# First pair of the first MLP layer: weight combinations built ahead on GpSimd, and the activation pieces and residual transposes rescheduled around them

A Trainium2 kernel in Tile, reviewed for correctness before it was run.

## The reference

~~~python
import math
import jax, jax.numpy as jnp
from jax import lax
import numpy as np
D_MODEL = 2048
BATCH = 1
SEQ = 512
DEPTH = 1
CHUNK = 64
N_MIXERS = 4
CONV_KERNEL = 31
LN_EPS = 1e-5
RWKV_HEAD_DIM = 64
RWKV_HEADS = D_MODEL // RWKV_HEAD_DIM
DECAY_LORA = 96
AAA_LORA = 96
GATE_LORA = 256
GN_EPS = 64e-5
SHORT_KERNEL = 3
FOX_HEAD_DIM = 128
FOX_HEADS = D_MODEL // FOX_HEAD_DIM
Q_BLOCK = 128
D_FF = 4 * D_MODEL
RMS_EPS = 1e-6
kernel_name = "hybrid_conformer_rwkv7_shortconv_fox_trunk"
def _n_layers_of(m):
    return (DEPTH - m + N_MIXERS - 1) // N_MIXERS
def rmsnorm(x, g):
    xf = x.astype(jnp.float32)
    y = xf * lax.rsqrt(jnp.mean(xf * xf, axis=-1, keepdims=True) + RMS_EPS)
    return (y * g.astype(jnp.float32)).astype(x.dtype)
def layernorm(x, g, b):
    xf = x.astype(jnp.float32)
    mu = jnp.mean(xf, axis=-1, keepdims=True)
    var = jnp.mean(jnp.square(xf - mu), axis=-1, keepdims=True)
    y = (xf - mu) * lax.rsqrt(var + LN_EPS)
    return (y * g.astype(jnp.float32) + b.astype(jnp.float32)).astype(x.dtype)
def causal_dwconv(x, w):
    K = w.shape[0]
    return lax.conv_general_dilated(
        x, w[:, None, :].astype(x.dtype), window_strides=(1,), padding=[(K - 1, 0)],
        dimension_numbers=('NWC', 'WIO', 'NWC'), feature_group_count=x.shape[-1])
def conformer_conv(h, w_in, b_in, dw, dw_b, ln_g, ln_b, w_out, b_out):
    u = h @ w_in + b_in
    val, gate = jnp.split(u, 2, axis=-1)
    u = val * jax.nn.sigmoid(gate)
    u = causal_dwconv(u, dw) + dw_b
    u = jax.nn.silu(layernorm(u, ln_g, ln_b))
    return u @ w_out + b_out
def rwkv7_time_mix(h, mu, w_rkv, w0, w1, w2, a0, a1, a2, g1, g2, k_k, k_a, r_k, gn_g, gn_b, w_o):
    B, T, D = h.shape
    H, N = RWKV_HEADS, RWKV_HEAD_DIM
    f32 = jnp.float32
    xx = jnp.pad(h, ((0, 0), (1, 0), (0, 0)))[:, :T] - h
    xr, xw, xk, xv, xa, xg = (h + xx * mu[i] for i in range(6))
    r = xr @ w_rkv[0]
    k = xk @ w_rkv[1]
    v = xv @ w_rkv[2]
    w = -jax.nn.softplus(-(w0 + jnp.tanh(xw @ w1) @ w2).astype(f32)) - 0.5
    a = jax.nn.sigmoid(a0 + (xa @ a1) @ a2)
    g = jax.nn.sigmoid(xg @ g1) @ g2
    kk = (k * k_k).astype(f32).reshape(B, T, H, N)
    kk = kk / jnp.maximum(jnp.sqrt(jnp.sum(kk * kk, axis=-1, keepdims=True)), 1e-12)
    k = k * (1 + (a - 1) * k_a)
    def heads(t):
        return t.astype(f32).reshape(B, T, H, N)
    r_h, k_h, v_h, a_h = heads(r), heads(k), heads(v), heads(a)
    decay = jnp.exp(-jnp.exp(w)).reshape(B, T, H, N)
    def to_chunks(t):
        return t.transpose(1, 0, 2, 3).reshape(T // CHUNK, CHUNK, B, H, N)
    xs = tuple(to_chunks(t) for t in (r_h, decay, k_h, v_h, -kk, kk * a_h))
    def frame_step(S, inp):
        r_t, w_t, k_t, v_t, a_t, b_t = inp
        sa = jnp.einsum('bhij,bhj->bhi', S, a_t)
        S = S * w_t[:, :, None, :] + sa[..., None] * b_t[:, :, None, :] + v_t[..., None] * k_t[:, :, None, :]
        y = jnp.einsum('bhij,bhj->bhi', S, r_t)
        return S, y
    def chunk_step(S, chunk):
        return lax.scan(frame_step, S, chunk)
    S0 = jnp.zeros((B, H, N, N), f32)
    _, y = lax.scan(chunk_step, S0, xs)
    y = y.reshape(T, B, H, N).transpose(1, 0, 2, 3)
    mean = jnp.mean(y, axis=-1, keepdims=True)
    var = jnp.mean(jnp.square(y - mean), axis=-1, keepdims=True)
    y = ((y - mean) * lax.rsqrt(var + GN_EPS)).reshape(B, T, D) * gn_g.astype(f32) + gn_b.astype(f32)
    bonus = (jnp.sum(r_h * k_h * r_k.astype(f32), axis=-1, keepdims=True) * v_h).reshape(B, T, D)
    y = (y + bonus).astype(h.dtype)
    return (y * g) @ w_o
def short_conv(h, w_in, conv_w, w_out):
    u = h @ w_in
    gate_b, gate_c, hv = jnp.split(u, 3, axis=-1)
    z = causal_dwconv(gate_c * hv, conv_w)
    return (gate_b * z) @ w_out
def fox_attention(h, w_qkvf, b_f, w_o):
    B, T, D = h.shape
    H, Dh = FOX_HEADS, FOX_HEAD_DIM
    f32 = jnp.float32
    u = h @ w_qkvf
    def heads(t):
        return t.reshape(B, T, H, Dh).transpose(0, 2, 1, 3)
    q, k, v = heads(u[..., :D]), heads(u[..., D:2 * D]), heads(u[..., 2 * D:3 * D])
    log_f = jax.nn.log_sigmoid((u[..., 3 * D:] + b_f).astype(f32))
    c = jnp.cumsum(log_f, axis=1).transpose(0, 2, 1)
    scale = 1.0 / math.sqrt(Dh)
    outs = []
    for blk in range(T // Q_BLOCK):
        q0 = blk * Q_BLOCK
        q1 = q0 + Q_BLOCK
        s = jnp.einsum('bhqd,bhkd->bhqk', q[:, :, q0:q1], k[:, :, :q1]).astype(f32) * scale
        s = s + c[:, :, q0:q1, None] - c[:, :, None, :q1]
        mask = (q0 + jnp.arange(Q_BLOCK))[:, None] >= jnp.arange(q1)[None, :]
        s = jnp.where(mask, s, -jnp.inf)
        p = jax.nn.softmax(s, axis=-1).astype(v.dtype)
        outs.append(jnp.einsum('bhqk,bhkd->bhqd', p, v[:, :, :q1]))
    o = jnp.concatenate(outs, axis=2).transpose(0, 2, 1, 3).reshape(B, T, D)
    return o @ w_o
def sq_relu_mlp(h, w1, w2):
    return jnp.square(jax.nn.relu(h @ w1)) @ w2
def setup_inputs(seed: int = 0) -> dict:
    key = jax.random.key(seed)
    ks = iter(jax.random.split(key, 48))
    D = D_MODEL
    nA, nB, nC, nD = (_n_layers_of(m) for m in range(N_MIXERS))
    H, N = RWKV_HEADS, RWKV_HEAD_DIM
    def nrm(shape, scale):
        return jax.random.normal(next(ks), shape, jnp.float32) * scale
    def gain(shape):
        return 1.0 + nrm(shape, 0.02)
    inp = {}
    inp["x"] = nrm((BATCH, SEQ, D), 1.0)
    inp["norm1_g"] = gain((DEPTH, D))
    inp["norm2_g"] = gain((DEPTH, D))
    inp["mlp_w1"] = nrm((DEPTH, D, D_FF), D ** -0.5)
    inp["mlp_w2"] = nrm((DEPTH, D_FF, D), D_FF ** -0.5)
    inp["cc_w_in"] = nrm((nA, D, 2 * D), D ** -0.5)
    inp["cc_b_in"] = nrm((nA, 2 * D), 0.02)
    inp["cc_dw"] = nrm((nA, CONV_KERNEL, D), CONV_KERNEL ** -0.5)
    inp["cc_dw_b"] = nrm((nA, D), 0.02)
    inp["cc_ln_g"] = gain((nA, D))
    inp["cc_ln_b"] = nrm((nA, D), 0.02)
    inp["cc_w_out"] = nrm((nA, D, D), D ** -0.5)
    inp["cc_b_out"] = nrm((nA, D), 0.02)
    inp["rw_mu"] = jax.random.uniform(next(ks), (nB, 6, D), jnp.float32)
    inp["rw_w_rkv"] = nrm((nB, 3, D, D), D ** -0.5)
    inp["rw_w0"] = jax.random.uniform(next(ks), (nB, D), jnp.float32, -6.0, -1.0)
    inp["rw_w1"] = nrm((nB, D, DECAY_LORA), D ** -0.5)
    inp["rw_w2"] = nrm((nB, DECAY_LORA, D), 0.5 * DECAY_LORA ** -0.5)
    inp["rw_a0"] = nrm((nB, D), 0.02)
    inp["rw_a1"] = nrm((nB, D, AAA_LORA), D ** -0.5)
    inp["rw_a2"] = nrm((nB, AAA_LORA, D), AAA_LORA ** -0.5)
    inp["rw_g1"] = nrm((nB, D, GATE_LORA), D ** -0.5)
    inp["rw_g2"] = nrm((nB, GATE_LORA, D), GATE_LORA ** -0.5)
    inp["rw_k_k"] = 0.85 + nrm((nB, D), 0.1)
    inp["rw_k_a"] = 1.0 + nrm((nB, D), 0.1)
    inp["rw_r_k"] = nrm((nB, H, N), 0.1)
    inp["rw_gn_g"] = gain((nB, D))
    inp["rw_gn_b"] = nrm((nB, D), 0.02)
    inp["rw_w_o"] = nrm((nB, D, D), D ** -0.5)
    inp["sc_w_in"] = nrm((nC, D, 3 * D), D ** -0.5)
    inp["sc_conv_w"] = nrm((nC, SHORT_KERNEL, D), SHORT_KERNEL ** -0.5)
    inp["sc_w_out"] = nrm((nC, D, D), D ** -0.5)
    w_qkv = nrm((nD, D, 3 * D), D ** -0.5)
    w_f = nrm((nD, D, FOX_HEADS), 0.1 * D ** -0.5)
    inp["fx_w_qkvf"] = jnp.concatenate([w_qkv, w_f], axis=-1)
    inp["fx_b_f"] = jax.random.uniform(next(ks), (nD, FOX_HEADS), jnp.float32, 1.0, 5.0)
    inp["fx_w_o"] = nrm((nD, D, D), D ** -0.5)
    inp["final_g"] = gain((D,))
    return inp
def reference(x, norm1_g, norm2_g, mlp_w1, mlp_w2,
              cc_w_in, cc_b_in, cc_dw, cc_dw_b, cc_ln_g, cc_ln_b, cc_w_out, cc_b_out,
              rw_mu, rw_w_rkv, rw_w0, rw_w1, rw_w2, rw_a0, rw_a1, rw_a2, rw_g1, rw_g2,
              rw_k_k, rw_k_a, rw_r_k, rw_gn_g, rw_gn_b, rw_w_o,
              sc_w_in, sc_conv_w, sc_w_out,
              fx_w_qkvf, fx_b_f, fx_w_o, final_g):
    for i in range(DEPTH):
        m, j = i % N_MIXERS, i // N_MIXERS
        h = rmsnorm(x, norm1_g[i])
        if m == 0:
            y = conformer_conv(h, cc_w_in[j], cc_b_in[j], cc_dw[j], cc_dw_b[j],
                               cc_ln_g[j], cc_ln_b[j], cc_w_out[j], cc_b_out[j])
        elif m == 1:
            y = rwkv7_time_mix(h, rw_mu[j], rw_w_rkv[j], rw_w0[j], rw_w1[j], rw_w2[j],
                               rw_a0[j], rw_a1[j], rw_a2[j], rw_g1[j], rw_g2[j],
                               rw_k_k[j], rw_k_a[j], rw_r_k[j], rw_gn_g[j], rw_gn_b[j], rw_w_o[j])
        elif m == 2:
            y = short_conv(h, sc_w_in[j], sc_conv_w[j], sc_w_out[j])
        else:
            y = fox_attention(h, fx_w_qkvf[j], fx_b_f[j], fx_w_o[j])
        x = x + y
        x = x + sq_relu_mlp(rmsnorm(x, norm2_g[i]), mlp_w1[i], mlp_w2[i])
    return rmsnorm(x, final_g)
_drawn_inputs = setup_inputs
def setup_inputs(seed=0):
    import zlib
    import numpy as np
    out = dict(_drawn_inputs(seed))
    spreads = {}
    factors = {'norm1_g': 4.382,
     'norm2_g': 3.318,
     'cc_b_in': 4.415,
     'cc_ln_g': 4.163,
     'cc_ln_b': 5.001,
     'cc_b_out': 3.082,
     'final_g': 8.082,
     'cc_dw_b': 6.826}
    for name, (base, spread) in spreads.items():
        noise = np.random.default_rng([zlib.crc32(name.encode()), seed]).standard_normal(out[name].shape)
        drawn = base * np.exp(spread * noise) if base else spread * noise
        out[name] = __import__('jax').numpy.asarray(drawn.astype(out[name].dtype))
    for name, factor in factors.items():
        out[name] = (out[name] * factor).astype(out[name].dtype)
    return out
~~~

## The kernel before

This version passed the check below.

Parts that the change does not touch are left out, as marked.

~~~python
from contextlib import ExitStack
import numpy as np
import concourse.bacc as bacc
import concourse.bass as bass
import concourse.tile as tile
from concourse import mybir
from concourse._compat import with_exitstack
from concourse.bass_utils import run_bass_kernel_spmd
from concourse.masks import make_identity
F32 = mybir.dt.float32
F32R = mybir.dt.float32r
AF = mybir.ActivationFunctionType
ALU = mybir.AluOpType
PSUM = bass.MemoryType.PSUM
P = 128
T = 512
D = 2048
FF = 8192
NT = D // P
NTOK = T // P
KC = 31
LN_EPS = 1e-5
RMS_EPS = 1e-6
GROUP = 8
NG = FF // P // GROUP
POOL_TAPS = 6
FILL = 120
LAST_POOL = 8
PE_TAPS = (16, 16)
ACT_TAPS = (7, 3)
GATE_A = 15
GATE_B = 5
B_STEPS = (3, 2)
B_ACT = (1, 1)
B_PE = (3, 6)
B_SUMS = (11, 13, 14)
B_DONE = 11
B_FROM = (3, 2)
C_EMIT = (3,)
AHEAD_OUT = (7, 9, 10, 11)
FIRST_POOL = 7
STAT_AT = 13
ROW_AT = 3
SQ_AT = (10, 12, 14, 15)
SQ_DVE = ()
LO_W0 = "vvvvvvgg"
LO_A = "ggggvvgggvvvgvgg"
LO_B = "gvgvgvgvgvgvgvgv"
LO_C = "vvvg"
BLOCKS = ("11", "12", "21", "22")
LOADS = {"P1": ("11",), "P2": ("21",), "P3": (), "P4": (), "P5": ("12",), "P6": ("22",), "P7": ()}
ORDER = [("P1", 0), ("P5", 0), ("P2", 0), ("P1", 1), ("P5", 1), ("P2", 1), ("P6", 0), ("P6", 1), ("P3", 0), ("P7", 0),
         ("P7", 1), ("P3", 1), ("P4", 0), ("P4", 1)]
FIRST = ("P1", "P5", "P6", "P2", "P7", "P3", "P4")
LEFT = {"P1": 0, "P4": 1, "P2": 2, "P5": 3, "P6": 4, "P7": 5, "P3": 6}
FORE = 1024
BANK = {"P1": "X", "P6": "X", "P7": "X", "P4": "X", "P5": "Y", "P3": "Y", "P2": "Z"}
READS = {"P1": "11", "P6": "12", "P7": "22", "P4": "21", "P5": "22", "P3": "12", "P2": "11"}
OPENS = ("P1", "P5", "P2")
LO_POOL = ("P2",)
SLOTS = 7
FETCH = ((0, 2), (0, 6), (0, 10), (1, 12))
V_G1, V_G2, V_BV, V_BG, V_DWB, V_LNG, V_LNB, V_BOUT = (16 * i for i in range(8))
V_DW = 128
V_END = V_DW + KC * NT
HT = T // 2
@with_exitstack
def trunk(ctx: ExitStack, tc: tile.TileContext, xT, x2d, vec, fg, w_in, w_out, w1s, w2s, w2b, out):
    nc = tc.nc
    const = ctx.enter_context(tc.tile_pool(name="const", bufs=1))
    tmp = ctx.enter_context(tc.tile_pool(name="tmp", bufs=10))
    eps_rms = const.tile([P, 1], F32, name="eps_rms")
    root0 = const.tile([P, 1], F32, name="root0")
    shift = const.tile([P, T], F32, name="shift")
    big = ctx.enter_context(tc.tile_pool(name="big", bufs=8))
    wts = ctx.enter_context(tc.tile_pool(name="wts", bufs=4))
    left = ExitStack()
    sides = left.enter_context(tc.tile_pool(name="sides", bufs=16))
    ctx.enter_context(tc.tile_pool(name="fill", bufs=1, side="right")).tile([P, FILL], F32, name="fill")
    right = ExitStack()
    early = right.enter_context(tc.tile_pool(name="early", bufs=1, side="right"))
    gone = ExitStack()
    fore = gone.enter_context(tc.tile_pool(name="fore", bufs=1, side="right"))
    dram = ctx.enter_context(tc.tile_pool(name="dram", bufs=1, space=bass.MemoryType.DRAM))
    psm = ctx.enter_context(tc.tile_pool(name="psm", bufs=6, space=PSUM))
    psx = ctx.enter_context(tc.tile_pool(name="psx", bufs=2, space=PSUM))
    def bank(tag="mm"):
        return (psm if tag == "mm" else psx).tile([P, 512], F32, tag=tag, name=tag)
    def engine(letter):
        return nc.vector if letter == "v" else nc.gpsimd
    class Plain:
        def __init__(self, src, eng):
            self.src, self.eng = src, eng
        def load(self):
            pass
        def sum(self):
            pass
        def make(self, hi, lo, cut=None):
            raw = wts.tile([P, 1024], F32, tag="raw", name="raw", bufs=4)
            if self.eng is None:
                nc.sync.dma_start(out=raw, in_=self.src)
                nc.scalar.copy(out=hi, in_=raw)
                for sl in (slice(0, 512), slice(512, 1024)):
                    st = bank("ax")
                    nc.scalar.copy(out=st, in_=hi[:, sl].bitcast(F32))
                    nc.vector.tensor_tensor(out=lo[:, sl], in0=raw[:, sl], in1=st, op=ALU.subtract)
                return
            for sl in (slice(0, cut), slice(cut, 1024)) if cut else (slice(0, 1024),):
                nc.sync.dma_start(out=raw[:, sl], in_=self.src[:, sl])
                nc.scalar.copy(out=hi[:, sl], in_=raw[:, sl])
                (nc.vector if sl.stop == cut else self.eng).tensor_tensor(out=lo[:, sl], in0=raw[:, sl], in1=hi[:, sl].bitcast(F32), op=ALU.subtract)
    class Lead(Plain):
        raw = None
        def load(self):
            if self.raw is None:
                self.raw = wts.tile([P, 1024], F32, tag="raw", name="raw", bufs=4)
                nc.sync.dma_start(out=self.raw, in_=self.src)
        def make(self, hi, lo):
            nc.scalar.copy(out=hi, in_=self.raw)
            self.eng.tensor_tensor(out=lo, in0=self.raw, in1=hi.bitcast(F32), op=ALU.subtract)
    class Sums:
        def __init__(self, src):
            self.src = src
            self.raw = {}
        def buffer(self, b):
            pool, tag, n = (wts, "raw", 4) if b in ("22", "5") else (big, "rb", 8)
            return pool.tile([P, 1024], F32, tag=tag, name=f"b{b}", bufs=n)
        def get(self, b, hs):
            if (b, hs) not in self.raw:
                self.raw[b, hs] = t = self.buffer(b)
                nc.sync.dma_start(out=t, in_=self.src[BLOCKS.index(b), hs])
            return self.raw[b, hs]
    class Factor:
        def __init__(self, sums, product, hs):
            self.sums, self.product, self.hs = sums, product, hs
        def load(self):
            for b in LOADS[self.product]:
                self.sums.get(b, self.hs)
        def sum(self):
            raw, hs = self.sums.raw, self.hs
            def less(to, x, y):
                nc.gpsimd.tensor_tensor(out=raw[to, hs], in0=raw[x, hs], in1=raw[y, hs], op=ALU.subtract)
                return raw[to, hs]
            if self.product == "P1":
                self.s = raw["11", hs]
            elif self.product == "P2":
                self.s = raw["21", hs]
            elif self.product == "P3":
                self.s = raw["22", hs]
            elif self.product == "P5":
                raw["5", hs] = self.sums.buffer("5")
                self.s = less("5", "12", "11")
            elif self.product == "P6":
                self.s = less("11", "22", "5")
            elif self.product == "P7":
                self.s = less("12", "22", "12")
            else:
                self.s = less("21", "21", "11")
        def make(self, hi, lo):
            nc.scalar.copy(out=hi, in_=self.s)
            if self.product in LO_POOL:
                nc.gpsimd.tensor_tensor(out=lo, in0=self.s, in1=hi.bitcast(F32), op=ALU.subtract)
                return
            for sl in (slice(0, 512), slice(512, 1024)):
                st = bank("ax")
                nc.scalar.copy(out=st, in_=hi[:, sl].bitcast(F32))
                nc.vector.tensor_tensor(out=lo[:, sl], in0=self.s[:, sl], in1=st, op=ALU.subtract)
    class Early:
        def __init__(self, src, raw, product):
            self.src, self.raw, self.product = src, raw, product
        def load(self):
            for b in {"P1": ("11", "12"), "P5": ("22",), "P6": ("21",)}.get(self.product, ()):
                if b not in self.raw:
                    pool, tag, n = (wts, "raw", 4) if b[0] == "1" else (big, "rb", 8)
                    self.raw[b] = t = pool.tile([P, 1024], F32, tag=tag, name=f"b{b}", bufs=n)
                    nc.sync.dma_start(out=t, in_=self.src[BLOCKS.index(b)])
        def sum(self):
            pass
        def make(self, hi, lo):
            raw = self.raw
            halves = (slice(0, 512), slice(512, 1024))
            def block(b):
                nc.scalar.copy(out=hi, in_=raw[b])
                nc.gpsimd.tensor_tensor(out=lo, in0=raw[b], in1=hi.bitcast(F32), op=ALU.subtract)
            def summed(x):
                for i, sl in enumerate(halves):
                    nc.scalar.copy(out=hi[:, sl], in_=work[x][i])
                    nc.vector.tensor_tensor(out=lo[:, sl], in0=work[x][i], in1=hi[:, sl].bitcast(F32), op=ALU.subtract)
            def less(to, x, y):
                for i, sl in enumerate(halves):
                    a, b = (work[z][i] if z in work else raw[z][:, sl] for z in (x, y))
                    nc.vector.tensor_tensor(out=work[to][i], in0=a, in1=b, op=ALU.subtract)
            if self.product == "P1":
                block("11")
                for i, sl in enumerate(halves):
                    nc.scalar.copy(out=work["A"][i], in_=raw["12"][:, sl])
                less("B", "A", "11")
            elif self.product == "P5":
                summed("B")
                less("A", "22", "B")
            elif self.product == "P6":
                summed("A")
            elif self.product == "P2":
                block("21")
                less("B", "A", "11")
            elif self.product == "P7":
                summed("B")
            elif self.product == "P3":
                block("22")
                less("A", "21", "A")
            else:
                summed("A")
    class Stream:
        AHEAD = 4
        LOAD = 3
        SUM = 0
        def __init__(self, items):
            self.items = items
            self.made = []
            self.summed = 0
        def emit(self, cut=None):
            i = len(self.made)
            for x in self.items[i : i + self.LOAD + 1]:
                x.load()
            while self.summed < min(i + self.SUM + 1, len(self.items)):
                self.items[self.summed].sum()
                self.summed += 1
            hi = wts.tile([P, 1024], F32R, tag="wh", name="wh")
            lo = wts.tile([P, 1024], F32R, tag="wl", name="wl")
            self.items[i].make(hi, lo, **({"cut": cut} if cut else {}))
            self.made.append((hi, lo))
        def get(self, i):
            while len(self.made) < min(i + 1 + self.AHEAD, len(self.items)):
                self.emit()
            return self.made[i]
    items = []
    for j in range(NT):
        items += [Plain(w_in[j, c], engine(LO_W0[4 * j + c]) if j < 2 else nc.gpsimd) for c in range(4)]
    for q in range(4):
        items += [Plain(w_out[q, c], None if q == 3 and c in (5, 7) else nc.gpsimd) for c in range(0 if q else 4, 8)]
    NPAIR = FF // P // 2
    LASTS = NPAIR - GROUP // 4
    for n in range(NPAIR):
        raw = {}
        items += [Early(w1s[n], raw, x) for x in FIRST]
    items += [Lead(w2b[0, n], nc.gpsimd) for n in range(4)]
    for g in range(NG):
        for q in range(2):
            sums = Sums(w2s[g, q])
            items += [Factor(sums, *x) for x in ORDER if x[1] == 0 or g < NG - 1]
    stream = Stream(items)
    cursor = [0]
    work = {}
    def chunk():
        got = stream.get(cursor[0])
        cursor[0] += 1
        return got
    v = early.tile([P, V_END], F32, name="v")
# ... lines 259 to 261 left out
    ident = early.tile([P, P], F32, name="ident")
    ones = early.tile([P, 1], F32, name="ones")
    early.tile([P, 8], F32, name="fill2")
    nc.vector.memset(ones, 1.0)
    mean1 = fore.tile([P, P], F32, name="mean1")
# ... lines 267 to 269 left out
    NU = 3
    us = [fore.tile([P, KC - 1 + T], F32, name=f"u{i}") for i in range(NU)]
    for u in us:
        nc.vector.memset(u[:, : KC - 1], 0.0)
    def inv_sqrt(var, eps_tile, eps, n):
        s = tmp.tile([P, n], F32, tag="st", name="s")
        nc.scalar.activation(out=s, in_=var, func=AF.Sqrt, bias=eps_tile, scale=1.0)
        y = tmp.tile([P, n], F32, tag="st", name="y")
        nc.vector.reciprocal(out=y, in_=s)
        ve = tmp.tile([P, n], F32, tag="st", name="ve")
        nc.vector.tensor_scalar(out=ve, in0=var, scalar1=eps, scalar2=-0.5, op0=ALU.add, op1=ALU.mult)
        yy = tmp.tile([P, n], F32, tag="st", name="yy")
        nc.vector.tensor_tensor(out=yy, in0=y, in1=y, op=ALU.mult)
        nc.vector.tensor_tensor(out=yy, in0=yy, in1=ve, op=ALU.mult)
        r = tmp.tile([P, n], F32, tag="st", name="r")
# ... lines 285 to 291 left out
    def split_scaled(src, g, name):
        hi = sides.tile([P, T], F32R, tag="hh", name=f"{name}h")
        lo = sides.tile([P, T], F32R, tag="hl", name=f"{name}l")
        nc.scalar.activation(out=hi, in_=src, func=AF.Copy, scale=g)
        nc.vector.scalar_tensor_tensor(out=lo, in0=src, scalar=g, in1=hi.bitcast(F32), op0=ALU.mult, op1=ALU.subtract)
        return hi, lo
    def mm3(ps, w, x, first, last, **how):
        (wh, wl), (xh, xl) = w, x
        nc.tensor.matmul(out=ps, lhsT=wh, rhs=xh, start=first, stop=False, **how)
        nc.tensor.matmul(out=ps, lhsT=wh, rhs=xl, start=False, stop=False, **how)
        nc.tensor.matmul(out=ps, lhsT=wl, rhs=xh, start=False, stop=last, **how)
    acc1 = early.tile([P, T], F32, name="acc1")
    acc2 = fore.tile([P, T], F32, name="acc2")
    xt = [early.tile([P, T], F32, tag="xa", bufs=16, name=f"xt{k}") for k in range(NT)]
# ... lines 306 to 319 left out
    def gate(j):
        pv, pg = pvg[j]
        tg = early.tile([P, T], F32, tag="t", name="tg", bufs=4)
        nc.vector.tensor_tensor(out=tg, in0=row1, in1=pg, op=ALU.mult)
        nc.vector.tensor_tensor(out=pv, in0=row1, in1=pv, op=ALU.mult)
        sig = early.tile([P, T], F32, tag="t", name="sig", bufs=4)
# ... lines 326 to 331 left out
    def d_tile(j):
        if j // 2 not in two:
            two[j // 2] = big.tile([P, 2 * T], F32, tag="rb", name="d")
        return two[j // 2][:, j % 2 * T :][:, :T]
    def conv(j, pool_taps, beside=None):
# ... lines 337 to 341 left out
        for k in range(pool_taps):
            a, w = tap(k)
            prod = fore.tile([P, T], F32, tag="prod", name="prod", bufs=3)
# ... lines 345 to 352 left out
            if pacc is None:
                pacc = fore.tile([P, T], F32, tag="pacc", name="pacc", bufs=2)
# ... lines 355 to 373 left out
    def sums(j):
# ... lines 375 to 382 left out
        else:
            nc.gpsimd.tensor_tensor(out=acc1, in0=acc1, in1=dj, op=ALU.add)
            sq = early.tile([P, T], F32, tag="t", name="sq", bufs=4)
# ... lines 386 to 392 left out
    with tc.manual_schedule():
        stream.AHEAD = 0
        sq_acc = bank("ax")
        ms = tmp.tile([P, NTOK], F32, tag="st", name="ms")
        def squares(b):
            t = big.tile([P, 2 * T], F32, tag="rb", name="xs")
# ... lines 399 to 405 left out
        for k in range(NT):
# ... lines 407 to 417 left out
            elif k < NT // 2:
                sq = early.tile([P, T], F32, tag="t", name="sq", bufs=4)
# ... lines 420 to 433 left out
        mq = tmp.tile([P, NTOK], F32, tag="st", name="mq")
# ... lines 435 to 442 left out
        for k in range(NT):
            if k == ROW_AT:
                row1 = fore.tile([P, T], F32, tag="row", name="row1", bufs=1)
# ... lines 446 to 454 left out
    def out_ahead(c):
        raw = wts.tile([P, 1024], F32, tag="raw", name="raw", bufs=4)
        nc.sync.dma_start(out=raw, in_=w_out[0, c])
        for i in range(2):
            r = raw[:, i * 512 : (i + 1) * 512]
            hi = early.tile([P, 512], F32R, tag="xa", bufs=16, name="oh")
            lo = early.tile([P, 512], F32R, tag="xa", bufs=16, name="ol")
# ... lines 462 to 464 left out
    diags = fore.tile([P, max(*PE_TAPS, 1), P], F32, tag="dg", name="dg", bufs=1)
# ... lines 466 to 476 left out
    H = T // 2
# ... lines 478 to 480 left out
    class Half:
        def __init__(self, s):
            self.s = s
            self.sl = slice(s * H, (s + 1) * H)
# ... lines 485 to 498 left out
        def gate(self):
            tg = early.tile([P, H], F32, tag="t", name="tg", bufs=4)
            nc.vector.tensor_tensor(out=tg, in0=row1[:, self.sl], in1=self.pg[:, :H], op=ALU.mult)
            sig = early.tile([P, H], F32, tag="t", name="sig", bufs=4)
# ... lines 503 to 507 left out
        def act_taps(self, lo, hi):
            for k in range(lo, hi):
                a, w = self.tap(k)
                prod = fore.tile([P, H], F32, tag="prod", name="prod", bufs=3)
                nc.scalar.activation(out=prod, in_=a, func=AF.Copy, scale=w)
                if k == 0:
                    self.pacc = fore.tile([P, H], F32, tag="pah", name="pah", bufs=2)
# ... lines 515 to 522 left out
        def dve_taps(self):
# ... lines 524 to 543 left out
            if self.np:
                nc.vector.tensor_tensor(out=dj, in0=dj, in1=self.pe[:, :H], op=ALU.add)
        def cols(self, base, src, first, last):
            for b in range(2):
                o = b * P + (self.s * H if src.shape[-1] == T else 0)
# ... lines 549 to 554 left out
        def square(self):
            self.sq = early.tile([P, H], F32, tag="t", name="sq", bufs=4)
            nc.scalar.activation(out=self.sq, in_=dl[:, self.sl], func=AF.Square)
        def small(self, name):
            return tmp.tile([P, 2], F32, tag="st", name=name)
        def moments(self):
            m2 = tmp.tile([P, 4], F32, tag="st", name="m2")
# ... lines 562 to 589 left out
    class Norm:
        def __init__(self, k, halves, lo_eng):
            if len(vs) == k:
                vs.append((sides.tile([P, T], F32R, tag="hh", name="vh"), sides.tile([P, T], F32R, tag="hl", name="vl")))
# ... lines 594 to 601 left out
        def scale(self):
# ... lines 603 to 605 left out
            self.v = early.tile([P, H * len(self.halves)], F32, tag="t", name="vj", bufs=4)
# ... lines 607 to 610 left out
    def pipeline(norms, after):
# ... lines 612 to 621 left out
        after(i)
    def out_mm(ps, w, k, sl, first, last):
        wh, wl = w
        hi, lo = vs[k]
# ... lines 626 to 629 left out
    with tc.manual_schedule():
        stream.AHEAD = 0
        held = [chunk() for _ in range(4)]
        A, B = Half(0), Half(1)
# ... lines 634 to 654 left out
        sq14 = early.tile([P, T], F32, tag="t", name="sq", bufs=4)
# ... lines 656 to 714 left out
        def after_b(k):
            out_mm(ps, wo[k], k, B.sl, False, k == NT - 1)
            if k < 8:
                for i in (2 * k, 2 * k + 1):
                    xr.append(early.tile([P, T], F32, tag="xa", bufs=16, name=f"xr{i}"))
                    nc.sync.dma_start(out=xr[i], in_=xT[:, i, :])
        pipeline([Norm(k, (B,), engine(LO_B[k])) for k in range(NT)], after_b)
        for _ in range(4):
            stream.emit()
    xt = xr
    gone.close()
    yr = right.enter_context(tc.tile_pool(name="yr", bufs=8, side="right", reuse_waits="tile"))
    prep = gone.enter_context(tc.tile_pool(name="prep", bufs=2, side="right", reuse_waits="tile"))
    HOME = {"P1": (sides, "hh", 16), "P5": (sides, "hh", 16), "P2": (sides, "hl", 16), "P6": (sides, "hl", 16),
            "P7": (early, "xa", 16), "P3": (early, "xa", 16), "P4": (yr, "y4", 8)}
    y = {}
    parts = {}
    acc = [[dram.tile([P, 512], F32, name=f"x2_{b}_{n}") for n in range(4)] for b in range(NTOK)]
    ss, r2 = shift[:, :20], shift[:, 20:24]
    first, second = slice(0, HT), slice(HT, T)
    sub = ALU.subtract
    def scaled(j, to):
        nc.scalar.activation(out=to, in_=xt[j], func=AF.Copy, scale=col(V_G2, j))
        parts[j] = to
    def y_sums(p, names, pool=None):
        if ("s", p) not in parts:
            t = pool.tile([P, 4 * HT], F32, tag="rb", name="ysums") if pool is big else prep.tile([P, 4 * HT], F32, tag="ysums", name="ysums", bufs=1)
            parts["s", p] = dict(zip(("s3", "s1", "s2", "s4"), (t[:, i * HT : (i + 1) * HT] for i in range(4))))
        s = parts["s", p]
        even, odd = parts[2 * p], parts.get(2 * p + 1)
        for x in names:
            if x == "s1":
                nc.vector.tensor_tensor(out=s["s1"], in0=even[:, first], in1=odd[:, first], op=ALU.add)
            elif x == "s2":
                nc.vector.tensor_tensor(out=s["s2"], in0=s["s1"], in1=even[:, second], op=sub)
            elif x == "s3":
                nc.vector.tensor_tensor(out=s["s3"], in0=even[:, second], in1=even[:, first], op=sub)
            else:
                nc.vector.tensor_tensor(out=s["s4"], in0=odd[:, second], in1=s["s2"], op=sub)
    def pieces(p, products):
        for x in products:
            pool, tag, n = (early, "t", 4) if p > 5 and x in ("P7", "P3") else HOME[x]
            t = pool.tile([P, T], F32R, tag=tag, name="y", bufs=n)
            if x in ("P1", "P2", "P4"):
                f = parts[2 * p + (x != "P1")][:, first if x == "P4" else second]
            else:
                f = parts["s", p][{"P5": "s1", "P6": "s2", "P7": "s3", "P3": "s4"}[x]]
            nc.scalar.copy(out=t[:, :HT], in_=f)
            nc.vector.tensor_tensor(out=t[:, HT:], in0=f, in1=t[:, :HT].bitcast(F32), op=sub)
            y[p, x] = t
    def residual(tiles, rows, pt, pool=early):
        n, width = tiles[0] // 4, len(tiles) * P
        for i, b in enumerate(rows):
            for j, x in enumerate(tiles):
                nc.tensor.transpose(out=pt[:, i * width + j * P :][:, :P], in_=xt[x][:, b * P : (b + 1) * P], identity=ident)
        if pool is early:
            x2, sq = (early.tile([P, 512], F32, tag="t", name=x, bufs=4) for x in ("x2", "sq"))
        else:
            t = prep.tile([P, 2 * T], F32, tag="x", name="x2")
            x2, sq = t[:, :T], t[:, T:]
        nc.scalar.copy(out=x2, in_=pt)
        for i, b in enumerate(rows):
            sl = slice(i * width, (i + 1) * width)
            nc.scalar.dma_start(out=acc[b][n][:, tiles[0] % 4 * P :][:, :width], in_=x2[:, sl])
            k = 5 * b + n + (tiles[0] % 4) // 2
            nc.scalar.activation(out=sq[:, sl], in_=pt[:, sl], func=AF.Square, accum_out=ss[:, k : k + 1])
    def evacuate(j, ps):
        nc.vector.scalar_tensor_tensor(out=xt[j], in0=ps, scalar=col(V_BOUT, j), in1=xt[j], op0=ALU.add, op1=ALU.add)
    def beside(q, c):
        j = 4 * q - 4
        if c == 2:
            for i in range(4):
                scaled(j + i, xt[j + i])
            y_sums(j // 2, ("s3", "s1", "s2", "s4"), big)
        elif c == 3:
            y_sums(j // 2 + 1, ("s3", "s1", "s2", "s4"), big)
        elif c in (4, 5):
            pieces(j // 2 + c - 4, ("P4",))
        if q == 3:
            pieces(c, ("P1", "P2", "P5", "P6", "P7", "P3"))
    with tc.manual_schedule():
        for n in range(4):
            evacuate(n, ps[n])
        for q in range(1, 4):
            ps = [bank() for _ in range(4)]
            stream.AHEAD = 3 if q < 3 else 2
            for c in range(8 if q < 3 else 6):
                w = chunk()
                for i in range(2):
                    k = 2 * c + i
                    out_mm(ps, [x[:, i * 512 : (i + 1) * 512] for x in w], k, slice(0, T), k == 0, k == NT - 1)
                    if c < 2:
                        residual(range(4 * q - 4, 4 * q), (k,), bank("ax"))
                beside(q, c)
            if q < 3:
                for n in range(4):
                    evacuate(4 * q + n, ps[n])
        work["A"], work["B"] = [bank() for _ in range(2)], [bank("ax") for _ in range(2)]
        stream.AHEAD = 0
        ends = [chunk() for _ in range(2)]
        xs = [prep.tile([P, 2 * T], F32, tag="x", name="xs") for _ in range(2)]
        for n in range(4):
            for k in range(12, NT):
                wh, wl = (x[:, k % 2 * 512 + n * P :][:, :P] for x in ends[k // 2 - 6])
                hi, lo = vs[k]
                for a, x in ((wh, hi), (wl, hi), (wh, lo)):
                    nc.tensor.matmul(out=ps[n], lhsT=a, rhs=x, start=False, stop=k == NT - 1 and x is lo)
            if n == 3:
                pieces(6, ("P1",))
                pieces(7, ("P1",))
            evacuate(12 + n, ps[n])
            if n < 2:
                scaled(12 + n, xs[0][:, n * T : (n + 1) * T])
            if n == 0:
                stream.emit()
            elif n == 1:
                y_sums(6, ("s1", "s2", "s3", "s4"), big)
                pieces(6, ("P4",))
            elif n == 2:
                scaled(14, xs[1][:, :T])
                y_sums(7, ("s3",))
                stream.emit()
        pieces(6, ("P5", "P6", "P2"))
        scaled(15, xs[1][:, T:])
        y_sums(7, ("s1", "s2"))
        pieces(7, ("P5", "P6", "P2"))
        stream.emit()
        y_sums(7, ("s4",))
        spill = [dram.tile([P, 2, 7 * HT], F32, name=f"spill{n}") for n in range(NPAIR)]
        pairs = {}
        slots = []
        def fetch(n, sl=slice(0, 7 * HT)):
            i = n % SLOTS
            if n not in pairs:
                pairs[n] = tuple(slots[i].tile([P, 7 * HT], F32R, tag=f"{x}{i}", name=x, bufs=1) for x in ("ah", "al"))
            for h in range(2):
                nc.sync.dma_start(out=pairs[n][h][:, sl].bitcast(F32), in_=spill[n][:, h, sl])
        class Squares:
            def __init__(self, n):
                self.n = n
                self.a = big.tile([P, 4 * HT], F32, tag="rb", name="four")
                self.block = dict(zip(("21", "11", "22", "12"), (self.a[:, i * HT : (i + 1) * HT] for i in range(4))))
            def relu(self):
                nc.scalar.activation(out=self.a, in_=self.a, func=AF.Relu)
            def square(self):
                nc.scalar.activation(out=self.a, in_=self.a, func=AF.Square)
            def home(self, tag, x):
                if self.n < LASTS:
                    return stage.tile(list(x.shape), F32R, tag=f"{tag}{x.shape[-1]}", name=tag)
                pool, t = (big, "rb") if self.n == LASTS else (wts, "raw")
                return pool.tile(list(x.shape), F32R, tag=t, name=tag, bufs=8 if pool is big else 4)
            def high(self):
# ... lines 867 to 870 left out
                if self.n < LASTS:
                    t = big.tile([P, 4 * HT], F32, tag="rb", name="sums")
                    s1, s2, s3, s4 = (t[:, i * HT : (i + 1) * HT] for i in range(4))
                    x = self.block
                    nc.gpsimd.tensor_tensor(out=s1, in0=x["21"], in1=x["22"], op=ALU.add)
                    nc.gpsimd.tensor_tensor(out=s2, in0=s1, in1=x["11"], op=sub)
                    nc.gpsimd.tensor_tensor(out=s3, in0=x["11"], in1=x["21"], op=sub)
                    nc.gpsimd.tensor_tensor(out=s4, in0=x["12"], in1=s2, op=sub)
                    self.parts.append((t, slice(3 * HT, 7 * HT)))
            def high_sums(self):
# ... lines 881 to 883 left out
            def low(self, i):
                if i < len(self.parts):
                    x = self.parts[i][0]
                    self.lo = self.home("sl", x)
                    nc.gpsimd.tensor_tensor(out=self.lo, in0=x, in1=self.hi[i].bitcast(F32), op=sub)
            def store(self, i, h):
                if i < len(self.parts) and self.n != LASTS:
                    nc.scalar.dma_start(out=spill[self.n][:, h, self.parts[i][1]], in_=(self.lo if h else self.hi[i]).bitcast(F32))
            def step(self, i):
# ... lines 893 to 909 left out
        late = ExitStack()
        stream.AHEAD = 3
        banks = {x: bank() for x in "0YZ1"}
        before = None
        for n in range(NPAIR):
            now = None
            for i, product in enumerate(FIRST):
                w = chunk()
                where = {"X": str(n % 2)}.get(BANK[product], BANK[product])
                x = banks[where]
                for p in range(8):
                    t = y[p, product]
                    wh, wl = (h[:, p * P : (p + 1) * P] for h in w)
                    nc.tensor.matmul(out=x, lhsT=wh, rhs=t, start=product in OPENS and p == 0, stop=p == 7, skip_group_check=True)
                    nc.tensor.matmul(out=x[:, :HT], lhsT=wl, rhs=t[:, :HT], start=False, stop=p == 7, skip_group_check=True)
                if now is None:
                    now = Squares(n)
                to = now.block[READS[product]]
                if product in ("P2", "P7", "P3"):
                    nc.vector.tensor_tensor(out=to, in0=x[:, :HT], in1=to, op=ALU.add)
                else:
                    nc.scalar.copy(out=to, in_=x[:, :HT])
                nc.vector.tensor_tensor(out=to, in0=x[:, HT:], in1=to, op=ALU.add)
                if before:
                    before.step(i)
                if n == 0:
                    if i < 2:
                        residual((12, 13), (2 * i, 2 * i + 1), banks["1Z"[i]], prep)
                        pieces(6 + i, ("P7", "P3"))
                    elif i == 2:
                        pieces(7, ("P4",))
                    elif i in (3, 5):
                        residual((14, 15), (i - 3, i - 2), banks["1"], prep)
                    elif i == 6:
                        gone.close()
                        stage = gone.enter_context(tc.tile_pool(name="stage", bufs=1, side="right", reuse_waits="tile"))
                        nc.vector.tensor_reduce(out=r2, in_=ss.rearrange("p (b n) -> p b n", n=5), axis=mybir.AxisListType.X, op=ALU.add)
                        nc.vector.tensor_scalar(out=r2, in0=r2, scalar1=1.0 / D, scalar2=RMS_EPS, op0=ALU.mult, op1=ALU.add)
                        nc.vector.reciprocal(out=r2, in_=r2)
                if n == NPAIR - 1:
                    if i == 3:
                        left.close()
                        gone.close()
                        slots += [ctx.enter_context(tc.tile_pool(name="slots", bufs=1, reuse_waits="tile"))] * 2
                        slots += [late.enter_context(tc.tile_pool(name="slots2", bufs=1, reuse_waits="tile"))] * 2
# ... lines 955 to 961 left out
        slots += [late.enter_context(tc.tile_pool(name="slots3", bufs=1, reuse_waits="tile"))] * (SLOTS - 4)
        res = ctx.enter_context(tc.tile_pool(name="res", bufs=1, side="right", reuse_waits="tile"))
        xres = late.enter_context(tc.tile_pool(name="xres", bufs=2, reuse_waits="tile"))
        x2 = {}
        for n in range(4):
            w = chunk()
            for b in range(NTOK):
# ... lines 969 to 972 left out
                x2[b, n] = res.tile([P, 512], F32, name=f"acc{b}{n}")
                nc.vector.tensor_scalar(out=x2[b, n], in0=ps, scalar1=r2[:, b : b + 1], scalar2=None, op0=ALU.mult)
            for i in ((0, 1), (2, 3, 4), (5,), ())[n]:
                before.step(i)
        stream.SUM, stream.LOAD = 2, 5
        six = [bank() for _ in range(6)]
    back = [(b, n) for n in range(4) for b in range(NTOK)]
    waits = []
    def residual_back(step):
        if step % 7 == 2 and back:
            b, n = back.pop(0)
            t = xres.tile([P, 512], F32, name="xb")
            nc.sync.dma_start(out=t, in_=acc[b][n])
            waits.append((x2[b, n], t))
        elif step % 7 == 5 and waits:
            x, t = waits.pop(0)
            nc.gpsimd.tensor_tensor(out=x, in0=x, in1=t, op=ALU.add)
    def add(b, n, ps, cs=slice(0, 512)):
        t = x2[b, n][:, cs]
        nc.vector.scalar_tensor_tensor(out=t, in0=ps, scalar=r2[:, b : b + 1], in1=t, op0=ALU.mult, op1=ALU.add)
        return t
    def seven(g, q, halves):
        order = "XYZ" if q else "ZYX"
        banks = {x: six[2 * i : 2 * i + 2] for i, x in enumerate(order)}
        for step, (product, hs) in enumerate(ORDER):
            if hs == halves:
                continue
            w = chunk()
            for i in range(2):
                sl = slice(i * 512, (i + 1) * 512)
                for s in range(2):
                    o = LEFT[product] * HT + s * P
                    left = tuple(y[:, o : o + P] for y in pairs[4 * g + 2 * hs + i])
                    mm3(banks[BANK[product]][s], left, tuple(y[:, sl] for y in w), product in OPENS and hs == 0 and i == 0,
                        hs == halves - 1 and i == 1, skip_group_check=True)
            if hs == halves - 1:
                row, col = (int(y) - 1 for y in READS[product])
                for s in range(2):
                    add((2 if row == 0 else 0) + s, 2 * q + col, banks[BANK[product]][s])
            if 0 < g < NG - 1:
                residual_back(step)
# ... lines 1014 to 1017 left out
    with tc.manual_schedule():
# ... lines 1019 to 1023 left out
        lasts = ctx.enter_context(tc.tile_pool(name="lasts", bufs=1, reuse_waits="tile"))
        wl2 = []
        for q in range(2):
            if q == 0:
                a = [lasts.tile([P, 2 * T], F32R, name=x) for x in ("ah", "al")]
                for y in range(2):
                    nc.sync.dma_start(out=a[y].bitcast(F32), in_=spill[NPAIR - 1][:, y, : 2 * T])
            for step in seven(NG - 1, q, 1):
                if step in (0, 6):
                    n = 2 * q + step // 6
                    raw = wts.tile([P, 1024], F32, tag="raw", name="raw", bufs=4)
                    nc.sync.dma_start(out=raw, in_=w2b[1, n])
                elif step in (2, 9):
                    wh, wl = (lasts.tile([P, 1024], F32R, tag=f"{x}{n}", name=x) for x in ("w2h", "w2l"))
                    nc.scalar.copy(out=wh, in_=raw)
                    nc.gpsimd.tensor_tensor(out=wl, in0=raw, in1=wh.bitcast(F32), op=ALU.subtract)
                    wl2.append((wh, wl))
    fgt = []
    for i in range(2):
        t = wts.tile([P, 1024], F32, tag="raw", name="fgt", bufs=4)
        nc.scalar.dma_start(out=t, in_=fg[i * 1024 : (i + 1) * 1024].partition_broadcast(P))
        fgt += [t[:, :512], t[:, 512:]]
    class Row:
        def __init__(self, b):
# ... lines 1048 to 1051 left out
            self.ss = tmp.tile([P, 5], F32, tag="st", name="ss")
        def piece(self, i, cs):
# ... lines 1054 to 1059 left out
            sq = big.tile([P, 1024], F32, tag="rb", name="sq", bufs=8)
# ... lines 1061 to 1065 left out
        def total(self):
            self.t, self.root, self.y, self.ve, self.r = (tmp.tile([P, 1], F32, tag="st", name=f"r{i}") for i in range(5))
# ... lines 1068 to 1103 left out
def kernel(x, norm1_g, norm2_g, mlp_w1, mlp_w2, cc_w_in, cc_b_in, cc_dw, cc_dw_b, cc_ln_g, cc_ln_b,
# ... lines 1105 to 1128 left out
    args = [nc.dram_tensor(f"in_{n}", a.shape, mybir.dt.from_np(a.dtype), kind="ExternalInput").ap() for n, a in arrays.items()]
    out = nc.dram_tensor("out_0", (T, D), F32, kind="ExternalOutput").ap()
# ... lines 1131 to 1135 left out
~~~

## The change

The hand-over from the output projection to the MLP should lose less time. For pair 0, the weight sums "5" (12 − 11) and "6" (22 − 5) are computed early on GpSimd into SBUF, so P1 and P5 can be emitted before the last projection matmuls, and P1, P5 and P6 no longer pass through the PSUM work banks. The y pieces for row pairs 6 and 7 are made more nearly in the order in which the products need them. The residual transposes are spread over products 0, 2, 4 and 5 through the `RESIDUAL` table.

~~~diff
--- before.py
+++ after.py
@@ -55,8 +55,9 @@
 LEFT = {"P1": 0, "P4": 1, "P2": 2, "P5": 3, "P6": 4, "P7": 5, "P3": 6}
 FORE = 1024
 BANK = {"P1": "X", "P6": "X", "P7": "X", "P4": "X", "P5": "Y", "P3": "Y", "P2": "Z"}
 READS = {"P1": "11", "P6": "12", "P7": "22", "P4": "21", "P5": "22", "P3": "12", "P2": "11"}
+RESIDUAL = {0: ((12, 13), (0, 1), "1"), 2: ((12, 13), (2, 3), "1"), 4: ((14, 15), (0, 1), "Z"), 5: ((14, 15), (2, 3), "1")}
 OPENS = ("P1", "P5", "P2")
 LO_POOL = ("P2",)
 SLOTS = 7
 FETCH = ((0, 2), (0, 6), (0, 10), (1, 12))
@@ -165,20 +166,26 @@
                 st = bank("ax")
                 nc.scalar.copy(out=st, in_=hi[:, sl].bitcast(F32))
                 nc.vector.tensor_tensor(out=lo[:, sl], in0=self.s[:, sl], in1=st, op=ALU.subtract)
     class Early:
-        def __init__(self, src, raw, product):
-            self.src, self.raw, self.product = src, raw, product
+        def __init__(self, src, raw, product, first):
+            self.src, self.raw, self.product, self.first = src, raw, product, first
         def load(self):
             for b in {"P1": ("11", "12"), "P5": ("22",), "P6": ("21",)}.get(self.product, ()):
                 if b not in self.raw:
                     pool, tag, n = (wts, "raw", 4) if b[0] == "1" else (big, "rb", 8)
                     self.raw[b] = t = pool.tile([P, 1024], F32, tag=tag, name=f"b{b}", bufs=n)
                     nc.sync.dma_start(out=t, in_=self.src[BLOCKS.index(b)])
         def sum(self):
             pass
+        def ahead(self):
+            raw = self.raw
+            for to, x, y in (("5", "12", "11"), ("6", "22", "5")):
+                raw[to] = big.tile([P, 1024], F32, tag="rb", name=f"t{to}", bufs=8)
+                nc.gpsimd.tensor_tensor(out=raw[to], in0=raw[x], in1=raw[y], op=ALU.subtract)
         def make(self, hi, lo):
             raw = self.raw
+            six = "6" if self.first else "A"
             halves = (slice(0, 512), slice(512, 1024))
             def block(b):
                 nc.scalar.copy(out=hi, in_=raw[b])
                 nc.gpsimd.tensor_tensor(out=lo, in0=raw[b], in1=hi.bitcast(F32), op=ALU.subtract)
@@ -189,9 +196,11 @@
             def less(to, x, y):
                 for i, sl in enumerate(halves):
                     a, b = (work[z][i] if z in work else raw[z][:, sl] for z in (x, y))
                     nc.vector.tensor_tensor(out=work[to][i], in0=a, in1=b, op=ALU.subtract)
-            if self.product == "P1":
+            if self.first and self.product in ("P1", "P5", "P6"):
+                block({"P1": "11", "P5": "5", "P6": "6"}[self.product])
+            elif self.product == "P1":
                 block("11")
                 for i, sl in enumerate(halves):
                     nc.scalar.copy(out=work["A"][i], in_=raw["12"][:, sl])
                 less("B", "A", "11")
@@ -201,14 +210,14 @@
             elif self.product == "P6":
                 summed("A")
             elif self.product == "P2":
                 block("21")
-                less("B", "A", "11")
+                less("B", six, "11")
             elif self.product == "P7":
                 summed("B")
             elif self.product == "P3":
                 block("22")
-                less("A", "21", "A")
+                less("A", "21", six)
             else:
                 summed("A")
     class Stream:
         AHEAD = 4
@@ -241,9 +250,9 @@
     NPAIR = FF // P // 2
     LASTS = NPAIR - GROUP // 4
     for n in range(NPAIR):
         raw = {}
-        items += [Early(w1s[n], raw, x) for x in FIRST]
+        items += [Early(w1s[n], raw, x, n == 0) for x in FIRST]
     items += [Lead(w2b[0, n], nc.gpsimd) for n in range(4)]
     for g in range(NG):
         for q in range(2):
             sums = Sums(w2s[g, q])
@@ -812,34 +821,29 @@
         work["A"], work["B"] = [bank() for _ in range(2)], [bank("ax") for _ in range(2)]
         stream.AHEAD = 0
         ends = [chunk() for _ in range(2)]
         xs = [prep.tile([P, 2 * T], F32, tag="x", name="xs") for _ in range(2)]
+        items[cursor[0]].ahead()
+        stream.emit()
+        stream.emit()
         for n in range(4):
             for k in range(12, NT):
                 wh, wl = (x[:, k % 2 * 512 + n * P :][:, :P] for x in ends[k // 2 - 6])
                 hi, lo = vs[k]
                 for a, x in ((wh, hi), (wl, hi), (wh, lo)):
                     nc.tensor.matmul(out=ps[n], lhsT=a, rhs=x, start=False, stop=k == NT - 1 and x is lo)
-            if n == 3:
-                pieces(6, ("P1",))
+            evacuate(12 + n, ps[n])
+            scaled(12 + n, xs[n // 2][:, n % 2 * T :][:, :T])
+            if n == 1:
+                y_sums(6, ("s1", "s2", "s3", "s4"), big)
+                pieces(6, ("P1", "P5"))
+            elif n == 2:
                 pieces(7, ("P1",))
-            evacuate(12 + n, ps[n])
-            if n < 2:
-                scaled(12 + n, xs[0][:, n * T : (n + 1) * T])
-            if n == 0:
-                stream.emit()
-            elif n == 1:
-                y_sums(6, ("s1", "s2", "s3", "s4"), big)
-                pieces(6, ("P4",))
-            elif n == 2:
-                scaled(14, xs[1][:, :T])
+                pieces(6, ("P6", "P2"))
                 y_sums(7, ("s3",))
-                stream.emit()
-        pieces(6, ("P5", "P6", "P2"))
-        scaled(15, xs[1][:, T:])
+        stream.emit()
         y_sums(7, ("s1", "s2"))
         pieces(7, ("P5", "P6", "P2"))
-        stream.emit()
         y_sums(7, ("s4",))
         spill = [dram.tile([P, 2, 7 * HT], F32, name=f"spill{n}") for n in range(NPAIR)]
         pairs = {}
         slots = []
@@ -932,15 +936,17 @@
                 nc.vector.tensor_tensor(out=to, in0=x[:, HT:], in1=to, op=ALU.add)
                 if before:
                     before.step(i)
                 if n == 0:
-                    if i < 2:
-                        residual((12, 13), (2 * i, 2 * i + 1), banks["1Z"[i]], prep)
-                        pieces(6 + i, ("P7", "P3"))
-                    elif i == 2:
+                    if i in RESIDUAL:
+                        tiles, rows, free = RESIDUAL[i]
+                        residual(tiles, rows, banks[free], prep)
+                    if i == 0:
+                        pieces(6, ("P4",))
+                    elif i in (1, 3):
+                        pieces(6 + i // 2, ("P7", "P3"))
+                    elif i == 4:
                         pieces(7, ("P4",))
-                    elif i in (3, 5):
-                        residual((14, 15), (i - 3, i - 2), banks["1"], prep)
                     elif i == 6:
                         gone.close()
                         stage = gone.enter_context(tc.tile_pool(name="stage", bufs=1, side="right", reuse_waits="tile"))
                         nc.vector.tensor_reduce(out=r2, in_=ss.rearrange("p (b n) -> p b n", n=5), axis=mybir.AxisListType.X, op=ALU.add)
~~~

## The check

The check is the build for the chip, then a run in the instruction-level simulator with its race detector on. The run must end, and the outputs must be finite and agree with the reference within bounds. The ways it can end:

A. it passes
B. a data race: two accesses to the same memory (SBUF, PSUM or DRAM) that nothing orders, a PSUM bank conflict among them
C. a semaphore race: a wait that different increments can meet, or an increment or clear that is not ordered with a wait and can change what the wait sees
D. deadlock or hang: instructions wait on each other for ever, whether the build finds the cycle, the simulator stops, or the run times out
E. NaN or inf turns up in an output or on the way
F. wrong values: finite, but they differ from the reference by more than the check allows
G. a read of memory that was never written or still holds another tile's data, or an access out of bounds
H. the build refuses the kernel: no space, an operand or instruction that the hardware rules do not allow, or a check of the builder such as low-precision accumulation
I. the chip stops the program with an error

## The review, before the run

**Weights built ahead.** `items[cursor[0]].ahead()` needs blocks 11, 12 and 22.
- With `AHEAD = 2` in q = 3, the chunk at c = 5 emits the last `w_out` item. `LOAD = 3` has then loaded P1, P5 and P6 of pair 0, so all four blocks exist.
- The algebra holds: "6" = 22 − 12 + 11, P7 takes "6" − 11, and P4 takes 21 − "6".
- `work["A"]` is now first written by P3's `less`, and `work["B"]` by P2's. Both come before their `summed` reads.

**wh/wl, 4 slots.** The two `ends` plus two early emits fill exactly four. The third emit follows the last projection matmul. Safe.

**rb, 8 slots.** Blocks 22, 21, 5, 6, the row-pair-6 sums and `four` make six. The earlier `ysums` tiles are finished. Safe.

**PSUM.** Four product banks plus two for A make six "mm" banks, once `ps` is evacuated. Bank "Z" is used for a residual at i = 4, after P2 was evacuated at i = 3. The next P2 opens with `start`. Bank "1" is idle throughout pair 0. Safe.

**Residual coverage.** The table holds the same four (tiles, rows) sets, so `ss` and `acc` are complete before the reduce at i = 6. `xt[12..15]` stay unscaled. Safe.

**hh/hl, 16 slots each.** By n == 1, the P1 and P5 pieces of p = 0..5 hold 12 hh slots and `vs[12..15]` hold the other 4.
- `pieces(6, ("P1", "P5"))` now stands at n == 1, while those four `vs` tiles are read by matmuls up to n == 3. The old code made its first hh piece only after the n == 3 matmuls.
- If only each engine's own order is kept, ScalarE can wait here, because the n = 2 and n = 3 matmuls need nothing further from it.
- If the whole written order governs slots, this is already a cycle.

**prep tag "x", 2 slots: the least trusted place.** `prep` has `bufs=2`. The two `xs` tiles take both slots: `xs[0]` holds parts 12 and 13, and `xs[1]` holds parts 14 and 15. `residual(..., prep)` asks for another tile of this tag: `t = prep.tile([P, 2 * T], F32, tag="x", name="x2")`.

In the old code, `pieces(6, ("P4",))` ran at n == 1 and P2 of p = 6 ran before the pair loop. `xs[0]` was therefore dead by i = 0, and `x2` took its slot.

In the new code the order at i = 0 is:
1. `residual((12, 13), (0, 1), banks["1"], prep)`, whose first write to the new tile is `nc.scalar.copy(out=x2, in_=pt)`.
2. `pieces(6, ("P4",))`, which reads `parts[13][:, first]`, a view of `xs[0]`, with `nc.scalar.copy` and then a VectorE subtract.

At step 1 both slots are live. `xs[0]` still has its step 2 reads to come, and `xs[1]` is read by `pieces(7, ("P4",))` at i = 4. The `x2` copy on ScalarE waits for `xs[0]` to be released. That release waits for a later ScalarE copy and the VectorE subtract that depends on it.

The region is under `tc.manual_schedule()`, so ScalarE presumably keeps the written order and the later copy cannot overtake. That is a closed cycle on one engine, and the builder should report it as a slot deadlock. The rest of the kernel fits order-preserving scheduling: in `beside`, P1, P2 and P4 always precede the P7 and P3 pieces that take over the `xt` slots.

Later residuals are fine: once `xs[0]` is free, one slot circulates while `xs[1]` lives until i = 4. Calling `pieces(6, ("P4",))` before the residual would remove this cycle.

The only escape is a manual schedule that still lets ready ScalarE work pass a blocked first write.

**Numerics.** The fp32 subtractions are the same and in the same order. Only their engine and location change.

Chances: A 0.11, B 0.01, C 0.01, D 0.79, E 0.01, F 0.02, G 0.03, H 0.02, I 0.00.

Forecast: D

## The result

The version deadlocked.

~~~text
DeadlockException: Deadlock detected!
Tile x2_5319 (needed by I-5320, InstTensorCopy from kernel.py::784) is waiting for a slot of tag 'x' of pool 'prep' (bufs=2); all of that tag's slots are held by xs_5146, xs_5147.
If the tiles on a line above must be live at the same time, raise bufs= for their tag or give some of them another tag.
  line 1137, in kernel: with tile.TileContext(nc) as tc:
~~~

## The repair

A later version passed the same check. Against the failing version:

~~~diff
--- before.py
+++ after.py
@@ -931,28 +931,28 @@
                 to = now.block[READS[product]]
                 if product in ("P2", "P7", "P3"):
                     nc.vector.tensor_tensor(out=to, in0=x[:, :HT], in1=to, op=ALU.add)
                 else:
                     nc.scalar.copy(out=to, in_=x[:, :HT])
                 nc.vector.tensor_tensor(out=to, in0=x[:, HT:], in1=to, op=ALU.add)
                 if before:
                     before.step(i)
                 if n == 0:
-                    if i in RESIDUAL:
-                        tiles, rows, free = RESIDUAL[i]
-                        residual(tiles, rows, banks[free], prep)
                     if i == 0:
                         pieces(6, ("P4",))
                     elif i in (1, 3):
                         pieces(6 + i // 2, ("P7", "P3"))
                     elif i == 4:
                         pieces(7, ("P4",))
-                    elif i == 6:
+                    if i in RESIDUAL:
+                        tiles, rows, free = RESIDUAL[i]
+                        residual(tiles, rows, banks[free], prep)
+                    if i == 6:
                         gone.close()
                         stage = gone.enter_context(tc.tile_pool(name="stage", bufs=1, side="right", reuse_waits="tile"))
                         nc.vector.tensor_reduce(out=r2, in_=ss.rearrange("p (b n) -> p b n", n=5), axis=mybir.AxisListType.X, op=ALU.add)
                         nc.vector.tensor_scalar(out=r2, in0=r2, scalar1=1.0 / D, scalar2=RMS_EPS, op0=ALU.mult, op1=ALU.add)
                         nc.vector.reciprocal(out=r2, in_=r2)
                 if n == NPAIR - 1:
                     if i == 3:
                         left.close()
                         gone.close()
~~~

## Which parts matter

Each of these was run through the same check:

- only the part of the repair at lines 940 to 942 (from `if i in RESIDUAL:`) of the failing version: produced NaN or inf ("NonfiniteError: x2_0_3_4149 has 65536 nan elements, 100%")
- only the part of the repair at lines 949 to 949 (from `elif i == 6:`) of the failing version: deadlocked, as before

## Why

**Code order.** Tag "x" of pool `prep` has two slots.
1. Before the last projection matmuls, `xs` makes two tiles of that tag. `scaled(12 + n, xs[n // 2][:, n % 2 * T :][:, :T])` puts parts 12 and 13 in `xs[0]`, and parts 14 and 15 in `xs[1]`. These are the holders, `xs_5146` and `xs_5147`.
2. In the pair loop at n == 0, i == 0, `residual(tiles, rows, banks[free], prep)` asks for a third tile of the tag. Its first write is `nc.scalar.copy(out=x2, in_=pt)`. Counting back from `work["A"], work["B"] = ...` at line 821 puts that copy at line 784, the line the tool names. This is the waiter, `x2_5319`.
3. Immediately after that residual call comes `pieces(6, ("P4",))`. For P4 of p = 6, `f` is `parts[13][:, first]`, a view of `xs[0]`. A ScalarE copy and a VectorE subtract read it.
4. `pieces(7, ("P4",))` at i == 4 reads `parts[15]`, a view of `xs[1]`.

**The cycle.** The `x2` copy waits for a slot. `xs[0]` is not released until the P4 copy and subtract of step 3 have run, and `xs[1]` not until step 4. Both P4 copies stand behind the `x2` copy on ScalarE under `tc.manual_schedule()`.

The holders show which call is stuck. Once any `x2` had received a slot, at most one `xs` could still hold one. The tool lists both, so it is the first prep residual, at i == 0.

The old code made P4 of p = 6 in the projection tail (`elif n == 1:`), before the loop, so `xs[0]` was dead by then. The change moved that reader behind the residual.

**The repair.** It calls the residual after the `pieces` chain of the same step. At i == 0 the last readers of `xs[0]` now precede the `x2` copy. At i == 2 an earlier `x2` slot circulates. At i == 4 `pieces(7, ("P4",))` also goes first. This cures the fault: the same slots and the same work remain, and the wait points backwards in program order.

**The parts.**
- Lines 940 to 942 alone remove the early call and no deadlock is reported. All four prep residuals are then gone, so `acc[b][3]` is never stored. `x2_0_3` is `acc[0][3]`, 128 × 512 = 65536 elements, all NaN. That is the missing call, not a second fault.
- Line 949 alone adds the later call but keeps the early one, and it deadlocks as before.

So removing the early call breaks the cycle, and the later call restores the stores. `elif i == 6:` becoming `if i == 6:` changes nothing by itself, since 6 is not a key of `RESIDUAL`.

The weights built by `ahead()`, the banks in `RESIDUAL` and the earlier `pieces(6, ("P1", "P5"))` have nothing to do with it. The repair leaves them as they are and passes.

**Not settled.** The exact ordering rule of `tc.manual_schedule()` is not printed; the result fits in-order ScalarE. Raising `bufs` for tag "x" to three, as the tool suggests, was not run, and whether the space allows it is not shown.

## On a chip

No program comes out of the build, so nothing reaches a chip in this form. If the same order and slot wait were emitted, ScalarE would wait on an instruction behind it in its own queue, which the Trainium skill's PSUM page calls strict FIFO, and the run would hang. Without the wait, and in the slot of `xs[0]`, the `x2` copy would overwrite the half of `parts[12]`, whose reads are done, and the Square activations into `sq` would overwrite the half of `parts[13]` before P4 of p = 6 reads it, giving wrong values; this rests on the code and was not run.

## The review in hindsight

The review was right in letter and in place. The deciding step was to list what remained to be read from each `xs` tile when the first prep residual asks for a slot: "At step 1 both slots are live." It then saw that the missing read of `xs[0]` stands one statement later on the same engine. Comparing with the old position of P4 of p = 6 showed why the previous version had been free of the cycle. Its proposed change, making P4 before the residual, is in substance the repair that passed.

It left one doubt open, over the hh slots: "If the whole written order governs slots, this is already a cycle." The repaired version keeps `pieces(6, ("P1", "P5"))` at n == 1 and passes, so the n = 2 and n = 3 matmuls could go on past ScalarE's wait. The review had given that reason itself, that those matmuls need nothing further from ScalarE.

## What to carry to other kernels

When a read of a pooled tile is moved later, list every new tile of the same tag whose first write now comes before that read, and count the live holders against `bufs`. A first write that waits for a slot must not stand ahead of the last reader of the holder whose slot it needs on the same in-order engine. If the two calls are independent, put the last reader first; here that order alone passed, with the same slot count.
